# A change to a kernel

A Trainium2 kernel in raw Bass. Each change is traced through the code before it is run; then its result is given, and at the end why.

## The inputs

From the reference program:

~~~python
D_MODEL = 1024
BATCH = 1
SEQ = 1024
DEPTH = 1
DEC_BATCH = 8
DEC_SEQ = 16
PAST_LEN = 128
CHUNK = 64
EPS = 1e-6
NEG_INF = -1e30
GDN_HEADS = 4
GDN_DK = 128
GDN_DV = 128
GDN_CONV = 4
GDN_QK = GDN_HEADS * GDN_DK
GDN_V = GDN_HEADS * GDN_DV
GDN_CONV_CH = 2 * GDN_QK + GDN_V
SWA_HEADS = 4
SWA_KV_HEADS = 2
SWA_GROUP = SWA_HEADS // SWA_KV_HEADS
SWA_HD = 64
WINDOW = 128
WIN_CHUNKS = WINDOW // CHUNK
SWA_Q = SWA_HEADS * SWA_HD
SWA_KV = SWA_KV_HEADS * SWA_HD
SC_WIDTH = 256
SC_CONV = 3
MEM_TOKENS = 256
MEM_HEADS = 4
MEM_HD = D_MODEL // MEM_HEADS
D_FF = 2816
FFN_CONV = 3
IN_SIZES = (GDN_CONV_CH, GDN_V, GDN_HEADS, GDN_HEADS, SWA_Q, SWA_KV, SWA_KV, SC_WIDTH, SC_WIDTH, SC_WIDTH)
D_IN = GDN_CONV_CH + GDN_V + 2 * GDN_HEADS + SWA_Q + 2 * SWA_KV + 3 * SC_WIDTH
MIX_WIDTH = GDN_V + SWA_Q + SC_WIDTH
kernel_name = "hymba_gdn_swa_shortconv_streaming_step"
~~~

The reference program's inputs, by name, type and shape:

~~~text
x_prompt: float32 [1, 1024, 1024]
x_sample: float32 [8, 16, 1024]
mem_prompt: float32 [1, 256, 1024]
state_gdn: float32 [1, 8, 4, 128, 128]
state_gdn_conv: float32 [1, 8, 3, 1536]
cache_swa_k: float32 [1, 8, 128, 2, 64]
cache_swa_v: float32 [1, 8, 128, 2, 64]
state_sc_conv: float32 [1, 8, 2, 256]
cache_mem_k: float32 [1, 8, 256, 4, 256]
cache_mem_v: float32 [1, 8, 256, 4, 256]
state_ffn_conv: float32 [1, 8, 2, 5632]
norm_mix_g: float32 [1, 1024]
w_in: float32 [1, 1024, 3336]
w_gdn_conv: float32 [1, 4, 1536]
gdn_a_log: float32 [1, 4]
gdn_dt_bias: float32 [1, 4]
gdn_norm_g: float32 [1, 128]
swa_q_norm_g: float32 [1, 64]
swa_k_norm_g: float32 [1, 64]
swa_sinks: float32 [1, 4]
w_sc_conv: float32 [1, 3, 256]
w_o: float32 [1, 1024, 1024]
norm_mem_g: float32 [1, 1024]
mem_in_norm_g: float32 [1, 1024]
w_mq: float32 [1, 1024, 1024]
w_mk: float32 [1, 1024, 1024]
w_mv: float32 [1, 1024, 1024]
mem_q_norm_g: float32 [1, 256]
mem_k_norm_g: float32 [1, 256]
w_mo: float32 [1, 1024, 1024]
norm_ffn_g: float32 [1, 1024]
w_up: float32 [1, 1024, 5632]
w_ffn_conv: float32 [1, 3, 5632]
w_down: float32 [1, 2816, 1024]
~~~

## The kernel

This version passes the check below. Parts that the changes do not touch are left out, as marked.

~~~python
from contextlib import ExitStack
import concourse.bass as bass
from concourse import mybir
F32 = mybir.dt.float32
F32R = mybir.dt.float32r
ALU = mybir.AluOpType
ACT = mybir.ActivationFunctionType
AX = mybir.AxisListType
P = 128
D = 1024
KD = D // P
TP = 1024
NB, TB = 8, 16
TS = NB * TB
T = TP + TS
NT = T // P
PT = TP // P
NP = 3
TC = T // NP
# ... lines 20 to 30 left out
V_MIX, V_MEM, V_MIN, V_FFN, V_MQ, V_GN, V_SQ, V_SK, V_GC, V_SC, V_FC = 0, 8, 16, 24, 32, 34, 35, 36, 37, 85, 91
# ... lines 32 to 46 left out
class Ctx:
    def __init__(self, nc, stack):
        self.nc, self.stack = nc, stack
    def sb(self, name, shape, dt=F32, side="left"):
        return self.stack.enter_context(self.nc.sbuf_tensor(name, shape, dt, side=side))
    def psum(self, name, shape, dt=F32):
        return self.stack.enter_context(self.nc.psum_tensor(name, shape, dt))
    def sem(self, name):
        return self.stack.enter_context(self.nc.semaphore(name))
    def phase(self):
        return Phase(self.nc)
class Phase(Ctx):
    def __init__(self, nc):
        super().__init__(nc, ExitStack())
        self.open = None
        self.sems = []
    def sem(self, name):
        s = super().sem(name)
        self.sems.append(s)
        return s
# ... lines 67 to 83 left out
def setup(nc, C, A, ffn_old, ahead):
    with C.phase() as ph:
# ... lines 86 to 91 left out
        loaded, ffn_landed, ready, turned, ffn_turned, copied = (ph.sem(f"s0_{n}") for n in (
            "loaded", "ffn_landed", "ready", "turned", "ffn_turned", "copied"))
        pool_step = ph.sem("s0_pool_step")
        ident, ones = C.ident, C.ones
        block = ph.block()
# ... lines 97 to 114 left out
        def _(sp):
            ahead(sp, "first")
            for to, frm in table[:8]:
                sp.dma_start(to, frm).then_inc(loaded, 16)
            sp.wait_ge(loaded, 16 * (len(table) + len(vectors)))
            sp.sem_inc(ready, 1)
        @block.scalar
        def _(act):
            for to, frm in table[8:] + vectors:
                act.dma_start(to, frm).then_inc(loaded, 16)
            act.dma_start(ffn_rows[:], A["state_ffn_conv"][0].rearrange("b i c -> (b i) c")).then_inc(ffn_landed, 16)
            ahead(act, "rest")
        @block.gpsimd
        def _(pool):
            step = stepper(pool, pool_step)
            step(nc.gpsimd.memset(ones[:], 1.0))
            step(nc.gpsimd.memset(C.eps[:], EPS))
            same_block(nc, step, ident[:], ones, 0)
            pool.sem_inc(ready, 1)
        @block.tensor
        def _(pe):
            pe.wait_ge(ready, 2)
            nc.tensor.transpose(tp[:, 0:91], rows_a[:], ident[0:91, 0:91])
            nc.tensor.transpose(tp[:, 91:179], rows_b[:], ident[0:88, 0:88])
            nc.tensor.transpose(tp[:, 179:223], rows_c[:], ident[0:44, 0:44]).then_inc(turned, 1)
            pe.wait_ge(ffn_landed, 16)
            for n in range(2 * NF):
                ins = nc.tensor.transpose(ffn_banks[:, n // 22, n % 22, :], ffn_rows[:, P * n:P * n + P], ident[0:16, 0:16])
            ins.then_inc(ffn_turned, 1)
        @block.vector
        def _(dve):
            dve.wait_ge(turned, 1)
            nc.vector.tensor_copy(C.vec[:], tp[:, 0:V_ALL]).then_inc(copied, 1)
            dve.wait_ge(ffn_turned, 1)
            for i in range(2):
                nc.vector.tensor_copy(ffn_old[:, 22 * i:22 * i + 22, :], ffn_banks[:, i]).then_inc(copied, 1)
            dve.wait_ge(copied, 3)
# ... lines 152 to 188 left out
def norm_turn(nc, C, tag, src, n_tiles, gain_col, out, out_lo=None, landed=(), ahead=None, with_masks=False,
              sums=None, split_first=None, room=None):
    with C.phase() as ph:
        group = 3 if n_tiles % 3 == 0 else n_tiles
        ng = n_tiles // group
        W = group * P
        have_sums = sums is not None
        if not have_sums:
            squares = ph.sb(f"{tag}_squares", [P, D])
            sums = ph.sb(f"{tag}_sums", [P, n_tiles])
        root = ph.sb(f"{tag}_root", [P, n_tiles])
        inv = ph.sb(f"{tag}_inv", [P, n_tiles])
        if room is None:
            xn = ph.sb(f"{tag}_xn", [P, 2, group, D])
        else:
            xn = room[:, 0:2 * group * D].rearrange("p (i t d) -> p i t d", i=2, t=group)
        banks = ph.psum(f"{tag}_banks", [P, 4, 512])
        blocks = ph.sb("same_block", [P, 7, P]) if with_masks else None
        summed, rooted, inverted, scaled, turned, high, low = (
            ph.sem(f"{tag}_{n}") for n in ("summed", "rooted", "inverted", "scaled", "turned", "high", "low"))
        block = ph.block()
        @block.sync
        def _(sp):
            if ahead:
                ahead(sp)
        @block.gpsimd
        def _(pool):
            if with_masks:
                masks(nc, C, blocks, pool, ph.sem("mask_steps"))
            if split_first:
                split_first(nc, pool)
        @block.scalar
        def _(act):
            def factors(g):
# ... lines 223 to 232 left out
                nc.scalar.activation(root[:, ts], sums[:, ts], ACT.Sqrt, scale=1.0 / D, bias=C.eps[:, 0:1]
                                     ).then_inc(rooted, 1)
            def turned_out(g):
                for k in range(KD):
                    i = g * KD + k
                    act.wait_ge(turned, i + 1)
                    nc.scalar.activation(out[:, k, g * W:g * W + W], banks[:, i % 4, 0:W], ACT.Copy,
                                         scale=C.vec[:, gain_col + k:gain_col + k + 1]).then_inc(high, 1)
# ... lines 241 to 246 left out
        def _(dve):
            def scale(g):
                ts = slice(g * group, (g + 1) * group)
                dve.wait_ge(rooted, g + 1)
                nc.vector.reciprocal(inv[:, ts], root[:, ts]).then_inc(inverted, 1)
                dve.wait_ge(inverted, g + 1)
                if g >= 2:
                    dve.wait_ge(turned, KD * (g - 1))
                for t in range(g * group, (g + 1) * group):
                    nc.vector.tensor_scalar(xn[:, g % 2, t % group, :], src[:, t, :], inv[:, t:t + 1], None,
                                            ALU.mult).then_inc(scaled, 1)
            scale(0)
            for g in range(ng):
                if g + 1 < ng:
                    scale(g + 1)
                if out_lo is not None:
                    for k in range(KD):
                        i = g * KD + k
                        dve.wait_ge(high, i + 1)
                        nc.vector.scalar_tensor_tensor(
                            out_lo[:, k, g * W:g * W + W], banks[:, i % 4, 0:W], C.vec[:, gain_col + k:gain_col + k + 1],
                            out[:, k, g * W:g * W + W].bitcast(F32), ALU.mult, ALU.subtract).then_inc(low, 1)
        @block.tensor
        def _(pe):
            for i in range(ng * KD):
                g, k = divmod(i, KD)
                pe.wait_ge(scaled, group * (g + 1))
                if i >= 4:
                    pe.wait_ge(high if out_lo is None else low, i - 3)
                for j in range(group):
# ... lines 277 to 282 stand in the diff
        self.raw = C.sb(f"{tag}_w_raw", [P, self.RING, KD, P], side="right")
        self.hi, self.lo = (C.sb(f"{tag}_w_{n}", [P, 2, KD, P], F32R, side="right") for n in ("hi", "lo"))
        self.landed = [C.sem(f"{tag}_w_landed{r}") for r in range(self.RING)]
        self.high, self.split = C.sem(f"{tag}_w_high"), C.sem(f"{tag}_w_split")
        self.dram = w_dram.rearrange("(k p) c -> p k c", p=P)
        self.columns = columns
    def load(self, sp, n):
        at = 0
        for c0, width in self.columns[n]:
            sp.dma_start(self.raw[:, n % self.RING, :, at:at + width], self.dram[:, :, c0:c0 + width]
                         ).then_inc(self.landed[n % self.RING], 16)
            at += width
# ... lines 295 to 300 stand in the diff
            nc.gpsimd.tensor_copy(self.hi[:, n], self.raw[:, n]).then_inc(self.high, 1)
            pool.wait_ge(self.high, n + 1)
            nc.gpsimd.tensor_tensor(self.lo[:, n], self.raw[:, n], self.hi[:, n].bitcast(F32), ALU.subtract
                                    ).then_inc(self.split, 1)
    def wait(self, engine, n):
        parts = sum(len(self.columns[m]) for m in range(n % self.RING, n + 1, self.RING))
        engine.wait_ge(self.landed[n % self.RING], 16 * parts)
# ... lines 308 to 324 left out
def in_projection(nc, C, A, O, M, hi, lo, weights, spill):
    tiles = column_tiles()
    n_tiles = len(tiles)
    RING = weights.RING
# ... lines 329 to 335 left out
    with C.phase() as ph:
        w_hi, w_lo, high, split = weights.hi, weights.lo, weights.high, weights.split
# ... lines 338 to 346 left out
        banks = ph.psum("proj_banks", [P, 2 * NP, 512])
# ... lines 348 to 357 left out
        block = ph.block()
# ... lines 359 to 389 left out
        def _(pe):
# ... lines 391 to 397 left out
            def turn_state(m):
                W = 3 if m < 2 else 4
# ... lines 400 to 476 left out
        def _(pool):
            def store_state(m):
                W = 3 if m < 2 else 4
# ... lines 480 to 485 left out
            for pad in range(14):
                W = 3 if pad < 2 else 4
# ... lines 488 to 510 left out
        def _(dve):
            steps = 0
            def taps(W, pad, vec0, stride):
                nonlocal steps
                L = xp_len(W) - (W - 1)
# ... lines 516 to 528 left out
            def gather_tail(m):
                W = 3 if m < 2 else 4
# ... lines 531 to 535 left out
            def save_state(m):
                W = 3 if m < 2 else 4
# ... lines 538 to 580 left out
def column_norms(nc, C, tag, items, ahead=None, landed=None):
    RING = 4
    n_items = len(items)
    with C.phase() as ph:
        squares = ph.sb(f"{tag}_squares", [P, RING, T])
        logs = ph.sb(f"{tag}_logs", [P, n_items, T])
        banks = ph.psum(f"{tag}_sums", [P, 2 * NP, 512])
        squared_pool, squared_dve, summed, logged, rooted, normed = (ph.sem(f"{tag}_{n}") for n in (
# ... lines 589 to 598 left out
        block = ph.block()
        @block.sync
        def _(sp):
            if ahead:
                ahead(sp)
        @block.gpsimd
        def _(pool):
            if landed:
                pool.wait_ge(*landed)
            for n, mine in enumerate(by_pool):
                if mine:
                    square(nc.gpsimd, pool, n, squared_pool)
# ... lines 611 to 625 left out
        def _(act):
            for m in range(n_items):
                act.wait_ge(summed, through[m])
                bank = (m % 2) * NP
                nc.scalar.activation(logs[:, m, :].rearrange("p (n c) -> p n c", n=NP), banks[:, bank:bank + NP, 0:TC],
                                     ACT.Ln, scale=items[m][3], bias=C.eps[:, 0:1]).then_inc(logged, 1)
            for m in range(n_items):
                act.wait_ge(logged, m + 1)
                nc.scalar.activation(logs[:, m, :], logs[:, m, :], ACT.Exp, scale=-0.5).then_inc(rooted, 1)
        @block.vector
        def _(dve):
            if landed:
                dve.wait_ge(*landed)
            for n, pools in enumerate(by_pool):
                if not pools:
                    square(nc.vector, dve, n, squared_dve)
            for m in range(n_items):
                dve.wait_ge(rooted, m + 1)
                for x, out, gain in zip(items[m][0], items[m][1], items[m][4]):
                    nc.vector.scalar_tensor_tensor(out, x, gain, logs[:, m, :], ALU.mult, ALU.mult).then_inc(normed, 1)
# ... lines 646 to 650 left out
def gates(nc, C, M, scratch):
    with C.phase() as ph:
        raw, pos, neg, e, l = (ph.sb(f"gate_{n}", [P, NT, HEADS]) for n in ("raw", "pos", "neg", "e", "l"))
# ... lines 654 to 656 left out
        sums = ph.psum("gate_sums", [P, 2, NT, HEADS])
# ... lines 658 to 660 left out
        turned, act_step, dve_step, summed, gc_ready, gc_turned, gc_copied, gc_stored = (ph.sem(f"g_{n}") for n in (
            "turned", "act_step", "dve_step", "summed", "gc_ready", "gc_turned", "gc_copied", "gc_stored"))
        g, beta, up, tail, bu, gc = (M[n] for n in ("g", "beta", "up", "tail", "beta_up", "gc"))
        block = ph.block()
# ... lines 665 to 728 left out
def delta_net(nc, C, A, O, M, spill):
    q, kv, beta, tail, bu = M["q"], M["kv"], M["beta"], M["tail"], M["beta_up"]
    S_TILE, E_ALL = NT - 1, NT
# ... lines 732 to 735 left out
    def cols(e):
        t = tile_of(e)
        return slice(P * t, P * t + P)
    with C.phase() as ph:
# ... lines 740 to 751 left out
        X, XT = ph.sb("inv", [P, 2, HEADS, P]), ph.sb("inv_t", [P, 2, HEADS, P])
        ZT, on = (tri[:, 512 * i:512 * i + 512].rearrange("p (h c) -> p h c", h=HEADS) for i in range(2))
# ... lines 754 to 761 left out
        ss, root, inv = (ph.sb(f"out_{n}", [P, 2, HEADS]) for n in ("squares", "root", "inv"))
        banks = [ph.psum(f"gdn_bank_{n}", [P, HEADS, P]) for n in range(8)]
# ... lines 764 to 778 left out
        GROUPS = ((S_TILE, NT), (0, 4), (4, PT))
# ... lines 780 to 785 left out
        block = ph.block()
# ... lines 787 to 807 left out
        def _(pe):
# ... lines 809 to 874 left out
            def sample_ws(c):
                bank = banks[7 - 2 * c]
# ... lines 877 to 960 left out
            for e in range(1, E_ALL):
                more = e + 1 < E_ALL
# ... lines 963 to 1101 left out
        def _(pool):
# ... lines 1103 to 1115 left out
            def qk_mask(g):
                lo, hi = GROUPS[g]
# ... lines 1118 to 1189 left out
        def _(dve):
# ... lines 1191 to 1196 left out
            def compact(e):
# ... lines 1198 to 1200 left out
                bank = banks[e % 2]
# ... lines 1202 to 1221 left out
            def eliminate():
                L, Y = square(tri), square(sol)
                for j in range(B32 - 1):
                    below, done = B32 - 1 - j, j + 1
                    part = prod[:, 0:done * below].rearrange("p (c r) -> p c r", r=below)
# ... lines 1227 to 1229 left out
            def eliminate_sample():
# ... lines 1231 to 1233 left out
                for j in range(H - 1):
                    below, done = H - 1 - j, j + 1
                    part = prod[:, 0:2 * done * below].rearrange("p (b c r) -> p b c r", b=2, r=below)
# ... lines 1237 to 1330 left out
            for e in range(1, E_ALL):
                more = e + 1 < E_ALL
# ... lines 1333 to 1352 left out
def attention(nc, C, tag, scale, hide, sinks, scores, sample_scores, values, dest, loads=None, buffers=None,
              early=None, sample_copies=None, direct=None, before=None,
              inv_norm=None):
    slots, turned_parts, new_scores = sample_scores or (None, None, None)
    with C.phase() as ph:
# ... lines 1358 to 1369 left out
        block = ph.block()
# ... lines 1371 to 1374 left out
        def _(sp):
            if loads:
                loads(sp, B, s)
        @block.tensor
        def _(pe):
# ... lines 1380 to 1400 left out
            def turn(t):
                pe.wait_ge(s["normed"], t + 1)
                if t:
                    pe.wait_ge(s["turned_copied"], t)
                for half in range(2):
                    for h in range(HEADS):
                        ins = nc.tensor.transpose(t_bank[:, 4 * half + h, :], p[:, t % 2, h, P * half:P * half + P],
                                                  C.ident[:])
                ins.then_inc(s["turned"], 1)
# ... lines 1410 to 1435 left out
        def _(dve):
# ... lines 1437 to 1441 left out
            def maxima(t):
# ... lines 1443 to 1446 left out
                src = s_bank[:, i]
                if hide:
# ... lines 1449 to 1454 left out
                    src = p[:, i]
# ... lines 1456 to 1503 left out
        def _(act):
# ... lines 1505 to 1513 left out
            def exponentials(t):
# ... lines 1515 to 1519 left out
                src = p if hide else s_bank
                for h in range(HEADS):
                    nc.scalar.activation(p[:, i, h, :], src[:, i, h, :], ACT.Exp, bias=nm[:, i, h:h + 1],
                                         scale=factor[:, t, h:h + 1] if factor is not None else 1.0 if hide else scale,
# ... lines 1524 to 1553 left out
class WindowPast:
    def __init__(self, C, A):
        self.k, self.v = C.sb("swa_k_past", [P, NB, P]), C.sb("swa_v_past", [P, NB, P])
        self.landed = C.sem("swa_past_landed")
        self.A = A
    def load(self, sp):
        for to, name in ((self.k, "cache_swa_k"), (self.v, "cache_swa_v")):
            sp.dma_start(to[:], self.A[name][0].rearrange("b k h d -> k b (h d)")).then_inc(self.landed, 16)
def window_attention(nc, C, A, O, M, past, ahead):
# ... lines 1563 to 1576 left out
    def early_pe(pe, B, s, t_bank, o_bank):
        pe.wait_ge(B["landed"], 32)
        for n, group in enumerate(groups):
            if n == 2:
                pe.wait_ge(B["copied"], 2)
            bank = t_bank if n % 2 == 0 else o_bank
            for j, (what, t) in enumerate(group):
                src = B["kp"][:, t, :] if what == "kp" else (sk if what == "k" else sv)[:, 0, P * t:P * t + P]
# ... lines 1585 to 1588 left out
        for n, (to, frm) in enumerate(((B["kpT"][:, 0:4], t_bank[:, 0:4]), (B["kpT"][:, 4:8], t_bank[:, 4:8]),
                                       (B["v"][:, 0:8], o_bank[:]), (B["v"][:, 8], t_bank[:, 0]),
                                       (B["k_rows"][:], t_bank[:, 1:3]))):
# ... lines 1592 to 1634 left out
class RowWeights:
    RING = 3
    def __init__(self, C, tag, matrices, side="left"):
        self.raw = C.sb(f"{tag}_w_raw", [P, self.RING, D], side=side)
        self.landed = [C.sem(f"{tag}_w_landed{r}") for r in range(self.RING)]
        self.slices = [w[P * k:P * k + P, :] for w in matrices for k in range(KD)]
# ... lines 1641 to 1644 left out
    def load_first(self, sp):
        for i in range(self.RING):
            self.load(sp, i)
# ... lines 1648 to 1651 left out
    def wait(self, engine, i):
        engine.wait_ge(self.landed[i % self.RING], 16 * (i // self.RING + 1))
def memory_projections(nc, C, actT, weights, outs):
    SPLIT_RING = 3
    n_slices = len(weights.slices)
    with C.phase() as ph:
        w_hi, w_lo = (ph.sb(f"mkv_w_{n}", [P, SPLIT_RING, D], F32R) for n in ("hi", "lo"))
        a_hi, a_lo = (ph.sb(f"mkv_act_{n}", [P, KD, 2 * P], F32R) for n in ("hi", "lo"))
        banks = ph.psum("mkv_banks", [P, 8, 512])
        act_high, act_split, w_high, w_split, multiplied, copied = (ph.sem(f"mkv_{n}") for n in (
            "act_high", "act_split", "w_high", "w_split", "multiplied", "copied"))
        block = ph.block()
        @block.sync
        def _(sp):
            weights.load_rest(sp, w_split)
# ... lines 1667 to 1679 left out
        def _(act):
            nc.scalar.activation(a_hi[:], actT[:], ACT.Copy).then_inc(act_high, 1)
            for i in range(n_slices):
                weights.wait(act, i)
                if i >= SPLIT_RING:
                    act.wait_ge(multiplied, i - SPLIT_RING + 1)
                nc.scalar.activation(w_hi[:, i % SPLIT_RING, :], weights.at(i), ACT.Copy).then_inc(w_high, 1)
        @block.gpsimd
        def _(pool):
            for i in range(n_slices):
                pool.wait_ge(w_high, i + 1)
                nc.gpsimd.tensor_tensor(w_lo[:, i % SPLIT_RING, :], weights.at(i), w_hi[:, i % SPLIT_RING, :].bitcast(F32),
                                        ALU.subtract).then_inc(w_split, 1)
        @block.vector
        def _(dve):
            dve.wait_ge(act_high, 1)
            nc.vector.tensor_tensor(a_lo[:], actT[:], a_hi[:].bitcast(F32), ALU.subtract).then_inc(act_split, 1)
            for m, out in enumerate(outs):
                dve.wait_ge(multiplied, KD * (m + 1))
                for g in range(4):
                    nc.vector.tensor_copy(out[:, g // 2, 512 * (g % 2):512 * (g % 2) + 512], banks[:, 4 * m + g, :]
                                          ).then_inc(copied, 1)
def row_projection(nc, C, tag, actT, n_tiles, weights, out, sums, residual=None, loaded=False):
    A_RING, together = 4, 3
    with C.phase() as ph:
        w_hi, w_lo = ph.sb(f"{tag}_w_hi", [P, KD, D], F32R), ph.sb(f"{tag}_w_lo", [P, KD, D], F32R)
        a_hi, a_lo = (ph.sb(f"{tag}_act_{n}", [P, A_RING, KD, P], F32R) for n in ("hi", "lo"))
        banks = ph.psum(f"{tag}_banks", [P, 8, 512])
# ... lines 1708 to 1713 left out
        block = ph.block()
# ... lines 1715 to 1717 left out
        def _(sp):
            if not loaded:
                weights.load_first(sp)
            weights.load_rest(sp, w_split)
            for t, rows in enumerate(residual or ()):
                sp.dma_start(out[:, t, :], rows).then_inc(r_landed[t], 16)
# ... lines 1724 to 1748 left out
        def _(act):
            def act_hi_part(t):
                if t >= A_RING:
                    act.wait_ge(projected, 2 * (t - A_RING + 1))
                nc.scalar.activation(a_hi[:, t % A_RING], act_tile(t), ACT.Copy).then_inc(act_high, 1)
            act_hi_part(0)
            for k in range(KD):
                weights.wait(act, k)
                nc.scalar.activation(w_hi[:, k], weights.at(k), ACT.Copy).then_inc(w_high, 1)
                if k + 1 < together:
                    act_hi_part(k + 1)
            def sum_of_squares(t):
# ... lines 1761 to 1763 left out
                nc.scalar.activation(squares[:], out[:, t, :], ACT.Square, accum_out=sums[:, t:t + 1]).then_inc(summed, 1)
# ... lines 1765 to 1771 left out
        def _(pool):
            for k in range(KD):
                pool.wait_ge(w_high, k + 1)
                nc.gpsimd.tensor_tensor(w_lo[:, k], weights.at(k), w_hi[:, k].bitcast(F32), ALU.subtract
                                        ).then_inc(w_split, 1)
            for t in range(together, n_tiles):
                pool.wait_ge(act_high, t + 1)
                nc.gpsimd.tensor_tensor(a_lo[:, t % A_RING], act_tile(t), a_hi[:, t % A_RING].bitcast(F32), ALU.subtract
                                        ).then_inc(act_split_later, 1)
        @block.vector
        def _(dve):
            for t in range(together):
                dve.wait_ge(act_high, t + 1)
                nc.vector.tensor_tensor(a_lo[:, t], act_tile(t), a_hi[:, t].bitcast(F32), ALU.subtract
                                        ).then_inc(act_split_first, 1)
            for n in range(2 * n_tiles):
                t, half = divmod(n, 2)
                to = out[:, t, 512 * half:512 * half + 512]
                if residual and half == 0:
# ... lines 1791 to 1797 stand in the diff
        banks = ph.psum(f"{tag}_banks", [P, 2 * NP, 512])
# ... lines 1799 to 1812 stand in the diff
                pe.wait_ge(squared, n + 1)
                for t in range(NT):
                    ins = nc.tensor.matmul(sums[:, t, n // 2:n // 2 + 1], squares[:, n % 2, P * t:P * t + P], C.ones[:, 0:1],
                                           start=(n + t == 0), stop=(n % 2 == 1), skip_group_check=True)
                ins.then_inc(summed, 1)
            for n in range(n_tiles):
                pe.wait_ge(split, n + 1)
                if n >= 2:
# ... lines 1821 to 1826 stand in the diff
                                                   stop=(k == KD - 1 and i == 2))
                    ins.then_inc(projected, 1)
                if n:
                    sum_squares(n - 1)
            sum_squares(n_tiles - 1)
        @block.scalar
        def _(act):
            def weights_high(n):
                weights.wait(act, n)
# ... lines 1836 to 1841 stand in the diff
                    ins = nc.scalar.activation(out[:, n, TC * p:TC * p + TC], banks[:, (n % 2) * NP + p, 0:TC], ACT.Copy)
                ins.then_inc(freed, 1)
                if n + 2 < n_tiles:
                    weights_high(n + 2)
            act.wait_ge(summed, n_tiles)
# ... lines 1847 to 1857 stand in the diff
                nc.vector.tensor_tensor(squares[:, n % 2, :], out[:, n, :], out[:, n, :], ALU.mult).then_inc(squared, 1)
            dve.wait_ge(rooted, 1)
            nc.vector.reciprocal(inv_norm[:], root[:]).then_inc(inverted, 1)
            dve.wait_ge(inverted, 1)
def memory_kv(nc, C, A, O, kT, v):
    with C.phase() as st:
        rows = st.sb("mem_rows", [P, 2, D])
        landed = [st.sem(f"mem_landed{t}") for t in range(2)]
        weights = RowWeights(st, "mkv", (A["w_mk"][0], A["w_mv"][0]))
        def load_rows(sp):
            for t in range(2):
                sp.dma_start(rows[:, t, :], A["mem_prompt"][0, P * t:P * t + P, :]).then_inc(landed[t], 16)
            weights.load_first(sp)
        mT = st.sb("mem_t", [P, KD, MEM])
        norm_turn(nc, C, "nm", rows, 2, V_MIN, mT, landed=landed, ahead=load_rows)
        k = rows
        memory_projections(nc, C, mT, weights, (k, v))
        with C.phase() as ph:
            squares = ph.sb("mk_squares", [P, 256])
            sums, root, inv = (ph.sb(f"mk_{n}", [P, 2 * HEADS]) for n in ("sums", "root", "inv"))
            banks = ph.psum("mk_turned", [P, 4, 512])
            summed, rooted, inverted, normed, turned, copied = (ph.sem(f"mk_{n}") for n in (
# ... lines 1880 to 1883 left out
            def _(sp):
                sp.dma_start(O["p_mem_v"][0, 0].rearrange("(t p) h d -> p t (h d)", p=P), v[:]).then_inc(stored, 16)
                sp.wait_ge(normed, 2 * HEADS)
                sp.dma_start(O["p_mem_k"][0, 0].rearrange("(t p) h d -> p t (h d)", p=P), k[:]).then_inc(stored, 16)
                sp.wait_ge(stored, 32)
            @block.scalar
            def _(act):
                for n in range(2 * HEADS):
                    t, h = divmod(n, HEADS)
                    if n:
                        act.wait_ge(summed, n)
                    nc.scalar.activation(squares[:], k[:, t, 256 * h:256 * h + 256], ACT.Square,
                                         accum_out=sums[:, n:n + 1]).then_inc(summed, 1)
                act.wait_ge(summed, 2 * HEADS)
                nc.scalar.activation(root[:], sums[:], ACT.Sqrt, scale=1.0 / 256, bias=C.eps[:, 0:1]).then_inc(rooted, 1)
            @block.vector
            def _(dve):
                dve.wait_ge(rooted, 1)
                nc.vector.reciprocal(inv[:], root[:]).then_inc(inverted, 1)
                dve.wait_ge(inverted, 1)
# ... lines 1904 to 1908 left out
                for n in range(4):
                    dve.wait_ge(turned, n + 1)
# ... lines 1911 to 1913 left out
            def _(pe):
                pe.wait_ge(normed, 2 * HEADS)
                for n in range(4):
                    for j in range(2):
                        for t in range(2):
                            f = 2 * n + j
                            ins = nc.tensor.transpose(banks[:, n, 256 * j + P * t:256 * j + P * t + P],
                                                      k[:, t, P * f:P * f + P], C.ident[:])
                    ins.then_inc(turned, 1)
def memory_attention(nc, C, A, qT, inv_norm, kT, v, attnT):
# ... lines 1924 to 1998 left out
    def sample_copies(dve, B, s, o_bank):
        for m in range(HEADS * NB):
# ... lines 2001 to 2003 left out
            nc.vector.tensor_tensor(B["kbT"][:, m % 2], o_bank[:, 4 * (m % 2):4 * (m % 2) + 4, :].rearrange(
                "p (j k) c -> p j (k c)", j=2), over(C.vec[:, V_MQ:V_MQ + 2], MEM), ALU.mult).then_inc(B["k_copied"], 1)
# ... lines 2006 to 2029 left out
    attention(nc, C, "ma", 1.0 / 16, False, None, scores, None, values, dest, loads, buffers, None, sample_copies,
              {"scores": sample_scores, "clear": clear, "masks": masks}, None, inv_norm)
class FfnWeights:
    def __init__(self, C, A):
        self.raw = C.sb("up_raw", [P, 2, KD, P])
        self.d_raw = C.sb("down_raw", [P, D])
        self.hi, self.lo = (C.sb(f"up_{n}", [P, 2, KD, P], F32R) for n in ("hi", "lo"))
        self.high, self.split = ([C.sem(f"f_{n}_{s}") for s in "gv"] for n in ("w_high", "split"))
        self.w_up = A["w_up"][0].rearrange("(k p) c -> p k c", p=P)
        self.w_down = A["w_down"][0]
        self.w_landed = [C.sem(f"f_w_landed_{s}") for s in "gv"]
        self.d_landed = C.sem("f_d_landed")
    def load_up(self, sp, s, f):
# ... lines 2043 to 2052 stand in the diff
    def load_first(self, sp):
        self.load_up(sp, 0, 0)
        self.load_up(sp, 1, 0)
        self.load_down(sp, 0)
def ffn(nc, C, A, O, h, hi, lo, old, weights):
    W = 3
    L = xp_len(W)
    LY = L - (W - 1)
    NG = 2 * NT
    with C.phase() as ph:
        raw, d_raw, w_landed, d_landed = weights.raw, weights.d_raw, weights.w_landed, weights.d_landed
# ... lines 2064 to 2074 stand in the diff
                "up", "evacuated", "padded", "tailed", "tap0", "conv"))
        d_split, d_high, silued, gated, a_high, a_ready, down, added, conv_step, zeroed = (
            ph.sem(f"f_{n}") for n in ("d_split", "d_high", "silued", "gated", "a_high", "a_ready", "down",
                                       "added", "conv_step", "zeroed"))
        turned, copied = ph.sem("f_turned"), ph.sem("f_copied")
        G, V = 0, 1
        LAST = NG * (NF - 1)
        row_slots = [(raw[0:18].rearrange("p s k c -> p (s k c)"), 4)] + [(y[0:18, s], 2) for s in (G, V)] + [
            (xp[0:18, s], 2) for s in (G, V)]
        slot_of = [(b, j) for b, (_, n) in enumerate(row_slots) for j in range(n)][:2 * NF // 4]
        block = ph.block()
        def cycles(engine, body):
            body(0, True, 0, True)
            body(1, True, 1, True)
            with engine.Fori(2, NF - 1) as f:
                body(f, True, 2, True)
            body(NF - 1, True, 2, False)
# ... lines 2092 to 2097 stand in the diff
                        sp.wait_ge(split[s], f)
                        weights.load_up(sp, s, f)
                    sp.wait_ge(d_split, f)
# ... lines 2101 to 2122 left out
        def _(pe):
            def project(s, f, before):
                pe.wait_ge(split[s], f + 1)
                if before and s == V:
                    pe.wait_ge(evacuated[V], f)
                if s == G and before >= 2:
                    pe.wait_ge(added, NG * (f - 1) - 2)
# ... lines 2130 to 2135 stand in the diff
                            n += 1
                    ins.then_inc(up[s], 1)
            def turn_rows(m):
                if m >= 3:
                    pe.wait_ge(copied, m - 2)
                for j in range(4):
                    s, i = divmod(4 * m + j, NF)
                    ins = nc.tensor.transpose(banks[0:18, NP + m % 3, P * j:P * j + P], tails[:, s, i, :], C.ident[:])
                ins.then_inc(turned, 1)
            def body(f, now, before, more):
                if now:
                    project(G, f, before)
                    project(V, f, before)
                else:
                    for s in (G, V):
# ... lines 2151 to 2153 left out
                if before:
                    pe.wait_ge(evacuated[G], f + 1 if now else NF)
                    pe.wait_ge(a_ready, f)
                    pe.wait_ge(d_split, f)
                    for n in range(NG):
                        t, half = divmod(n, 2)
                        bank = banks[:, d_bank[n % 5], :]
# ... lines 2161 to 2171 left out
        def _(act):
            def weights_high(s, f, before):
                act.wait_ge(w_landed[s], 16 * (f + 1))
                if before:
                    act.wait_ge(up[s], NP * f)
                nc.scalar.activation(w_hi[:, s], raw[:, s], ACT.Copy).then_inc(w_high[s], 1)
            def evacuate(s, f, before):
# ... lines 2179 to 2181 left out
                for p in range(NP):
                    act.wait_ge(up[s], NP * f + p + 1)
# ... lines 2184 to 2195 left out
            def body(f, now, before, more):
# ... lines 2197 to 2200 left out
                if before:
                    act.wait_ge(conv[G], f)
                    nc.scalar.activation(y[:, G, 0:LY], y[:, G, 0:LY], ACT.Silu).then_inc(silued, 1)
# ... lines 2204 to 2206 left out
                    nc.scalar.activation(d_hi[:], d_raw[:], ACT.Copy).then_inc(d_high, 1)
                    act.wait_ge(gated, f)
                    nc.scalar.activation(a_hi[:], a[:], ACT.Copy).then_inc(a_high, 1)
                if now:
                    evacuate(G, f, before)
                    first_tap(G, f, before)
# ... lines 2213 to 2218 stand in the diff
                act.wait_ge(conv[s], NF)
            for m, (b, j) in enumerate(slot_of):
                act.wait_ge(turned, m + 1)
                nc.scalar.activation(row_slots[b][0][:, 512 * j:512 * j + 512], banks[0:18, NP + m % 3, :], ACT.Copy
# ... lines 2223 to 2228 stand in the diff
                pool.wait_ge(w_high[s], f + 1)
                nc.gpsimd.tensor_tensor(w_lo[:, s], raw[:, s], w_hi[:, s].bitcast(F32), ALU.subtract).then_inc(split[s], 1)
            def pads(s, f, before):
# ... lines 2232 to 2241 left out
            def body(f, now, before, more):
                if now and before:
                    weights_low(V, f, before)
                if before:
                    pool.wait_ge(d_high, f)
                    nc.gpsimd.tensor_tensor(d_lo[:], d_raw[:], d_hi[:].bitcast(F32), ALU.subtract).then_inc(d_split, 1)
# ... lines 2248 to 2256 left out
        def _(dve):
# ... lines 2258 to 2267 left out
            def body(f, now, before, more):
                if before:
# ... lines 2270 to 2275 left out
                    nc.vector.tensor_tensor(a[:, 0:TP], y[:, G, 0:TP], y[:, V, 0:TP], ALU.mult)
                    nc.vector.tensor_tensor(seqs(a[:, TP:T]), xp_sample(y[:, G, :], W, 0, TB), xp_sample(y[:, V, :], W, 0, TB),
                                            ALU.mult).then_inc(gated, 1)
                    dve.wait_ge(a_high, f)
                    nc.vector.tensor_tensor(a_lo[:], a[:], a_hi[:].bitcast(F32), ALU.subtract).then_inc(a_ready, 1)
                if now:
                    taps(G, f)
                if before:
                    for n in range(NG):
                        t, half = divmod(n, 2)
                        to = h[:, t, 512 * half:512 * half + 512]
                        dve.wait_ge(down, NG * (f - 1) + n + 1)
# ... lines 2288 to 2293 stand in the diff
        C = Ctx(nc, stack)
        C.ident, C.ones, C.pair_ones = (C.sb(n, [P, P]) for n in ("ident", "ones", "pair_ones"))
        C.upto, C.after = C.sb("upto", [P, 2, P]), C.sb("after", [P, 2, P])
        C.block_mask = C.sb("block_mask", [P, P])
        C.upto_pairs, C.hide = C.sb("upto_pairs", [P, 2, 64]), C.sb("hide", [P, 3, 256])
        C.vec, C.k_gain = C.sb("vec", [P, V_ALL]), C.sb("k_gain", [P, 256])
        C.seq_mask = C.sb("seq_mask", [P, NB])
        C.h_sums = C.sb("h_sums", [P, NT])
        C.a_log, C.dt_bias, C.sinks, C.eps = (C.sb(n, [P, 4]) for n in ("a_log", "dt_bias", "sinks", "eps"))
        C.state_stored, C.window_stored, C.memory_stored, C.y_stored = (
            C.sem(f"{n}_stored") for n in ("state", "window", "memory", "y"))
        C.conv_stored, C.ffn_rows_stored = ([C.sem(f"{n}_stored{i}") for i in range(2)] for n in ("conv", "ffn_rows"))
        C.gc_landed = C.sem("gc_landed")
        C.spilled, C.spill_landed = [C.sem(f"spilled{i}") for i in range(2)], C.sem("spill_landed")
# ... lines 2308 to 2315 left out
        with ExitStack() as first:
# ... lines 2317 to 2322 left out
            with C.phase() as ph:
# ... lines 2324 to 2331 left out
                xn_hi, xn_lo = (ph.sb(f"x_{n}", [P, KD, T], F32R) for n in ("hi", "lo"))
                norm_turn(nc, C, "nx", x_rows, NT, V_MIX, xn_hi, xn_lo, landed=x_landed, with_masks=True,
                          room=C.mixT[:].rearrange("p k t -> p (k t)"),
                          split_first=weights.split_first)
# ... lines 2336 to 2349 left out
            with C.phase() as ph:
                past = WindowPast(ph, A)
                def ahead(sp):
                    load_spilled(sp)
                    past.load(sp)
                late_norms(nc, C, M, ahead)
                window_attention(nc, C, A, O, M, past, w_o.load_first)
        h = stack.enter_context(nc.sbuf_tensor("h", [P, NT, D], F32))
        row_projection(nc, C, "wo", C.mixT, NT, w_o, h, C.h_sums, residual=x_tiles, loaded=True)
        mix.close()
        attn = ExitStack()
        with ExitStack() as second:
            kT = second.enter_context(nc.sbuf_tensor("mem_k_t", [P, KD, MEM], F32))
            v = second.enter_context(nc.sbuf_tensor("mem_v", [P, 2, D], F32))
            memory_kv(nc, C, A, O, kT, v)
# ... lines 2365 to 2375 stand in the diff
            row_projection(nc, C, "mo", attnT, NT, RowWeights(ph, "mo", (A["w_mo"][0],)), h, C.h_sums)
# ... lines 2377 to 2384 stand in the diff
        "gdn_a_log", "gdn_dt_bias", "gdn_norm_g", "swa_q_norm_g", "swa_k_norm_g", "swa_sinks", "w_sc_conv", "w_o",
        "norm_mem_g", "mem_in_norm_g", "w_mq", "w_mk", "w_mv", "mem_q_norm_g", "mem_k_norm_g", "w_mo",
        "norm_ffn_g", "w_up", "w_ffn_conv", "w_down"]
# ... lines 2388 to 2393 left out
def kernel(**inputs):
# ... lines 2395 to 2400 left out
    for name in _INS:
        a = _np.ascontiguousarray(inputs[name])
        arrays[f"in_{name}"] = a
        A[name] = nc.dram_tensor(f"in_{name}", a.shape, _mybir.dt.from_np(a.dtype), kind="ExternalInput").ap()
# ... lines 2405 to 2409 left out
~~~

## The check

Each version is built for the chip and then run in the instruction-level simulator with its race detector on. The run must end, and the outputs must be finite and agree with the reference within bounds. A version can fail by a data race, a semaphore race, a deadlock, NaN or inf, wrong values, a read of memory that it has not written, or a refusal by the build. The simulator fills memory that was never written with NaN and refuses most reads of bytes that still belong to an earlier tile. The race detector takes semaphore waits and drains, with what follows from them, as order. Queue order serves between TensorE's matmuls and transposes, except in the row-tile case below; on another engine it does not order a compute instruction's write after an earlier compute instruction's read, whatever the distance. It also counts as data races, when nothing orders them, two engines on one PSUM bank and 32-partition quadrant, reads included; two matmuls from different row tiles of one tiling mode into one bank and quadrant; and two Pool instructions in which different Q7 cores both read or both write the same 16 partitions, the cores being counted from each operand's start partition. A wait on an engine's compute instruction covers its earlier compute instructions. Most reads of SBUF or PSUM bytes last written under another tensor's name are refused, padding included.

## Change 1, to the kernel above

~~~diff
--- before.py
+++ after.py
@@ -277,6 +277,68 @@
                     ins = nc.tensor.transpose(banks[:, i % 4, j * P:j * P + P], xn[:, g % 2, j, k * P:k * P + P],
                                               C.ident[:])
                 ins.then_inc(turned, 1)
+class NormParts:
+    GROUP, RING = 3, 4
+    def __init__(self, nc, C, ph, tag, src, sums, gain_col, hi, lo, xn, banks):
+        self.nc, self.C, self.src, self.sums, self.gain_col = nc, C, src, sums, gain_col
+        self.hi, self.lo, self.banks = hi, lo, banks
+        self.xn = xn.rearrange("p (i t d) -> p i t d", i=2, t=self.GROUP)
+        self.root, self.inv = (ph.sb(f"{tag}_{n}", [P, NT]) for n in ("root", "inv"))
+        self.rooted, self.inverted, self.scaled, self.turned, self.high, self.low = (
+            ph.sem(f"{tag}_{n}") for n in ("rooted", "inverted", "scaled", "turned", "high", "low"))
+    def factors(self):
+        self.nc.scalar.activation(self.root[:], self.sums[:], ACT.Sqrt, scale=1.0 / D, bias=self.C.eps[:, 0:1]
+                                  ).then_inc(self.rooted, 1)
+    def inverse(self, dve):
+        dve.wait_ge(self.rooted, 1)
+        self.nc.vector.reciprocal(self.inv[:], self.root[:]).then_inc(self.inverted, 1)
+        dve.wait_ge(self.inverted, 1)
+    def scale(self, dve, g):
+        if g >= 2:
+            dve.wait_ge(self.turned, KD * (g - 1))
+        for j in range(self.GROUP):
+            t = g * self.GROUP + j
+            self.nc.vector.tensor_scalar(self.xn[:, g % 2, j, :], self.src[:, t, :], self.inv[:, t:t + 1], None, ALU.mult
+                                         ).then_inc(self.scaled, 1)
+    def part(self, i):
+        g, k = divmod(i, KD)
+        return k, slice(g * TC, g * TC + TC), self.banks[i % self.RING][:, 0:TC], self.C.vec[:, self.gain_col + k:self.gain_col + k + 1]
+    def turn(self, pe, i):
+        g, k = divmod(i, KD)
+        pe.wait_ge(self.scaled, self.GROUP * (g + 1))
+        if i >= self.RING:
+            pe.wait_ge(self.low, i - self.RING + 1)
+        for j in range(self.GROUP):
+            ins = self.nc.tensor.transpose(self.banks[i % self.RING][:, j * P:j * P + P], self.xn[:, g % 2, j, k * P:k * P + P],
+                                           self.C.ident[:])
+        ins.then_inc(self.turned, 1)
+    def high_part(self, act, i):
+        k, cols, bank, gain = self.part(i)
+        act.wait_ge(self.turned, i + 1)
+        self.nc.scalar.activation(self.hi[:, k, cols], bank, ACT.Copy, scale=gain).then_inc(self.high, 1)
+    def low_part(self, dve, i):
+        k, cols, bank, gain = self.part(i)
+        dve.wait_ge(self.high, i + 1)
+        self.nc.vector.scalar_tensor_tensor(self.lo[:, k, cols], bank, gain, self.hi[:, k, cols].bitcast(F32), ALU.mult,
+                                            ALU.subtract).then_inc(self.low, 1)
+    def on_scalar(self, act):
+        for i in range(NP * KD):
+            self.high_part(act, i)
+    def on_vector(self, dve):
+        self.inverse(dve)
+        self.scale(dve, 0)
+        for i in range(NP * KD):
+            if i % KD == KD // 2 and i // KD + 1 < NP:
+                self.scale(dve, i // KD + 1)
+            self.low_part(dve, i)
+    def before_product(self, pe, p, k):
+        if p == 0 and k == 0:
+            for i in range(KD):
+                self.turn(pe, i)
+        i = KD * p + k + KD // 2
+        if KD <= i < NP * KD:
+            self.turn(pe, i)
+        pe.wait_ge(self.low, KD * p + k + 1)
 class FeatureWeights:
     RING = 2
     def __init__(self, C, tag, w_dram, columns):
@@ -295,6 +357,14 @@
     def load_first(self, sp):
         for n in range(self.RING):
             self.load(sp, n)
+    def high_first(self, nc, act, n):
+        self.wait(act, n)
+        nc.scalar.activation(self.hi[:, n], self.raw[:, n], ACT.Copy).then_inc(self.high, 1)
+    def low_parts(self, nc, pool, n_tiles):
+        for n in range(n_tiles):
+            pool.wait_ge(self.high, n + 1)
+            nc.gpsimd.tensor_tensor(self.lo[:, n % 2], self.raw[:, n % self.RING], self.hi[:, n % 2].bitcast(F32), ALU.subtract
+                                    ).then_inc(self.split, 1)
     def split_first(self, nc, pool):
         for n in range(2):
             self.wait(pool, n)
@@ -1791,7 +1861,7 @@
                     dve.wait_ge(r_landed[t], 16)
                 dve.wait_ge(projected, n + 1)
                 nc.vector.tensor_tensor(to, to, banks[:, n % 8, :], ALU.add).then_inc(freed, 1)
-def query_projection(nc, C, tag, hi, lo, weights, n_tiles, out, inv_norm):
+def query_projection(nc, C, tag, src, src_sums, gain_col, hi, lo, weights, n_tiles, out, inv_norm):
     RING = weights.RING
     with C.phase() as ph:
         w_hi, w_lo, high, split = weights.hi, weights.lo, weights.high, weights.split
@@ -1799,14 +1869,22 @@
         squares = ph.sb(f"{tag}_squares", [P, 2, T])
         root = ph.sb(f"{tag}_root", [P, NT, HEADS])
         sums = ph.psum(f"{tag}_sums", [P, NT, HEADS])
+        more = ph.psum(f"{tag}_more", [P, 512])
+        norm = NormParts(nc, C, ph, f"{tag}_norm", src, src_sums, gain_col, hi, lo,
+                         out[:].rearrange("p k t -> p (k t)")[:, KD * T - 6 * D:KD * T],
+                         [banks[:, NP + p, :] for p in range(NP)] + [more[:]])
         projected, freed, squared, summed, rooted, inverted = (ph.sem(f"{tag}_{n}") for n in (
             "projected", "freed", "squared", "summed", "rooted", "inverted"))
         block = ph.block()
         @block.sync
         def _(sp):
+            weights.load_first(sp)
             for n in range(RING, n_tiles):
                 sp.wait_ge(split, n - RING + 1)
                 weights.load(sp, n)
+        @block.gpsimd
+        def _(pool):
+            weights.low_parts(nc, pool, n_tiles)
         @block.tensor
         def _(pe):
             def sum_squares(n):
@@ -1821,6 +1899,8 @@
                     pe.wait_ge(freed, n - 1)
                 for p in range(NP):
                     for k in range(KD):
+                        if n == 0:
+                            norm.before_product(pe, p, k)
                         for i, (w, x) in enumerate(((w_hi, hi), (w_hi, lo), (w_lo, hi))):
                             ins = nc.tensor.matmul(banks[:, (n % 2) * NP + p, 0:TC], w[:, n % 2, k, :],
                                                    x[:, k, TC * p:TC * p + TC], start=(k == 0 and i == 0),
@@ -1836,6 +1916,10 @@
                 if n >= 2:
                     act.wait_ge(projected, NP * (n - 1))
                 nc.scalar.activation(w_hi[:, n % 2], weights.raw[:, n % RING], ACT.Copy).then_inc(high, 1)
+            norm.factors()
+            weights.high_first(nc, act, 0)
+            norm.on_scalar(act)
+            weights.high_first(nc, act, 1)
             for n in range(n_tiles):
                 for p in range(NP):
                     act.wait_ge(projected, NP * n + p + 1)
@@ -1847,11 +1931,8 @@
             nc.scalar.activation(root[:], sums[:], ACT.Sqrt, scale=1.0 / 256, bias=C.eps[:, 0:1]).then_inc(rooted, 1)
         @block.vector
         def _(dve):
+            norm.on_vector(dve)
             for n in range(n_tiles):
-                if n + 2 < n_tiles:
-                    dve.wait_ge(high, n + 3)
-                    nc.vector.tensor_tensor(w_lo[:, n % 2], weights.raw[:, n % RING], w_hi[:, n % 2].bitcast(F32),
-                                            ALU.subtract).then_inc(split, 1)
                 dve.wait_ge(freed, n + 1)
                 if n >= 2:
                     dve.wait_ge(summed, n - 1)
@@ -2043,10 +2124,11 @@
         sp.dma_start(self.raw[:, s], self.w_up[:, :, bass.ds(P * f + FF * s, P)]).then_inc(self.w_landed[s], 16)
     def load_down(self, sp, f):
         sp.dma_start(self.d_raw[:], self.w_down[bass.ds(P * f, P), :]).then_inc(self.d_landed, 16)
-    def split_first(self, nc, pool):
+    def high_first(self, nc, act, s):
+        act.wait_ge(self.w_landed[s], 16)
+        nc.scalar.activation(self.hi[:, s], self.raw[:, s], ACT.Copy).then_inc(self.high[s], 1)
+    def low_first(self, nc, pool):
         for s in range(2):
-            pool.wait_ge(self.w_landed[s], 16)
-            nc.gpsimd.tensor_copy(self.hi[:, s], self.raw[:, s]).then_inc(self.high[s], 1)
             pool.wait_ge(self.high[s], 1)
             nc.gpsimd.tensor_tensor(self.lo[:, s], self.raw[:, s], self.hi[:, s].bitcast(F32), ALU.subtract
                                     ).then_inc(self.split[s], 1)
@@ -2064,11 +2146,14 @@
         w_hi, w_lo, w_high, split = weights.hi, weights.lo, weights.high, weights.split
         d_hi, d_lo = ph.sb("down_hi", [P, D], F32R), ph.sb("down_lo", [P, D], F32R)
         xp = ph.sb("ffn_conv_in", [P, 2, L])
-        y = ph.sb("ffn_conv_out", [P, 2, LY + 2])
+        room = ph.sb("ffn_room", [P, 6 * D])
+        y = room[:, 0:2 * (LY + 2)].rearrange("p (s c) -> p s c", s=2)
         a = ph.sb("ffn_gated", [P, T])
         a_hi, a_lo = ph.sb("gated_hi", [P, T], F32R), ph.sb("gated_lo", [P, T], F32R)
         tails = ph.sb("ffn_tails", [P, 2, NF, 18])
         banks = ph.psum("ffn_banks", [P, 8, 512])
+        norm = NormParts(nc, C, ph, "nf", h, C.h_sums, V_FFN, hi, lo, room[:],
+                         [banks[:, n, :] for n in (3, 4, 5, 7)])
         d_bank = (2, 6, 7, 0, 1)
         up, evacuated, padded, tailed, tap0, conv = (
             [ph.sem(f"f_{n}_{s}") for s in "gv"] for n in (
@@ -2092,6 +2177,7 @@
             body(NF, False, 2, False)
         @block.sync
         def _(sp):
+            weights.load_first(sp)
             def body(f, now, before, more):
                 if now and before:
                     for s in (G, V):
@@ -2130,6 +2216,8 @@
                 for p in range(NP):
                     n = 0
                     for k in range(KD):
+                        if s == G and not before:
+                            norm.before_product(pe, p, k)
                         for wt, x in ((w_hi, hi), (w_hi, lo), (w_lo, hi)):
                             ins = nc.tensor.matmul(banks[:, NP * s + p, 0:TC], wt[:, s, k, :], x[:, k, TC * p:TC * p + TC],
                                                    start=(n == 0), stop=(n == 3 * KD - 1))
@@ -2213,6 +2301,10 @@
                     if more:
                         weights_high(G, f + 1, True)
                     evacuate(V, f, before)
+            norm.factors()
+            weights.high_first(nc, act, 0)
+            norm.on_scalar(act)
+            weights.high_first(nc, act, 1)
             cycles(act, body)
             for s in (G, V):
                 act.wait_ge(split[s], NF)
@@ -2223,6 +2315,7 @@
                                      ).then_inc(copied, 1)
         @block.gpsimd
         def _(pool):
+            weights.low_first(nc, pool)
             nc.gpsimd.memset(xp[:, :, 0:W - 1], 0.0).then_inc(zeroed, 1)
             pool.wait_ge(zeroed, 1)
             def weights_low(s, f, before):
@@ -2288,6 +2381,7 @@
                         if before >= 2:
                             dve.wait_ge(added, NG * (f - 2) + n + 1)
                         nc.vector.tensor_tensor(to, to, banks[:, d_bank[n % 5], :], ALU.add).then_inc(added, 1)
+            norm.on_vector(dve)
             cycles(dve, body)
 def program(nc, A, O):
     with ExitStack() as stack:
@@ -2365,11 +2459,9 @@
             with C.phase() as ph:
                 hn_hi, hn_lo = (ph.sb(f"hn_{n}", [P, KD, T], F32R, side="right") for n in ("hi", "lo"))
                 weights = FeatureWeights(ph, "mq", A["w_mq"][0], [[(P * n, P)] for n in range(KD)])
-                norm_turn(nc, C, "nh", h, NT, V_MEM, hn_hi, hn_lo, ahead=weights.load_first, sums=C.h_sums,
-                          split_first=weights.split_first)
                 qT = second.enter_context(nc.sbuf_tensor("mem_q_t", [P, KD, T], F32))
                 inv_norm = second.enter_context(nc.sbuf_tensor("mem_q_inv_norm", [P, NT, HEADS], F32))
-                query_projection(nc, C, "mq", hn_hi, hn_lo, weights, KD, qT, inv_norm)
+                query_projection(nc, C, "mq", h, C.h_sums, V_MEM, hn_hi, hn_lo, weights, KD, qT, inv_norm)
             attnT = attn.enter_context(nc.sbuf_tensor("mem_attn_t", [P, KD, T], F32, side="right"))
             memory_attention(nc, C, A, qT, inv_norm, kT, v, attnT)
         with C.phase() as ph:
@@ -2377,8 +2469,6 @@
         attn.close()
         hi, lo = (C.sb(f"h_{n}", [P, KD, T], F32R) for n in ("hi", "lo"))
         weights = FfnWeights(C, A)
-        norm_turn(nc, C, "nf", h, NT, V_FFN, hi, lo, ahead=weights.load_first, sums=C.h_sums,
-                          split_first=weights.split_first)
         ffn(nc, C, A, O, h, hi, lo, ffn_old, weights)
 _INS = ["x_prompt", "x_sample", "mem_prompt", "state_gdn", "state_gdn_conv", "cache_swa_k", "cache_swa_v",
         "state_sc_conv", "cache_mem_k", "cache_mem_v", "state_ffn_conv", "norm_mix_g", "w_in", "w_gdn_conv",
~~~

### Trace

1. Hunks in order.
- `NormParts` is new: `root`, `inv`, six semaphores, four bank views, and `xn` inside a caller's buffer.
- `FeatureWeights` gains `high_first` (Scalar) and `low_parts` (Pool).
- `query_projection` gains PSUM `more`, `norm` with `xn` in the tail of `out`, `load_first`, a Pool block and norm work on PE, Scalar and Vector. The Vector split of weights goes.
- `FfnWeights.split_first` becomes `high_first` plus `low_first`.
- `ffn` gets `room` (6*D), with `y` a view of it; `norm` uses banks 3, 4, 5, 7.
- `program` drops two `norm_turn` calls.

2. PSUM count. In the query phase, `banks` is 6 banks, `sums` (36 floats) is one and `more` is one, so 8 of 8. In `ffn` the 8 stay as they were.

3. SBUF space. In `ffn`, `room` is 24576 bytes against 2*1170*4 = 9360 for `y` before, taking LY+2 as 1170 (`xp_len` is not printed). The sum is:
- h 36864 and hi/lo 73728, making 110592;
- raw 8192, d_raw 4096, hi/lo 16384, making 139264;
- d_hi/d_lo 8192, making 147456;
- xp 9360 and room 24576, making 181392;
- a 4608 and a_hi/a_lo 9216, making 195216;
- tails 2*22*18*4 = 3168, making 198384;
- root and inv 72, making 198456.

The printed constants are 9728 (vec counted as 223 columns) and `ffn_old` is 44*16*4 = 2816, making 211000. The Trainium skill's SBUF page gives about 208 KiB usable, 212992, so about 1.9 KiB remains. Padding of the few small tensors takes less. Lines 2308 to 2315 are left out, and anything else persistent there is unknown. The query phase stands at about 210.5 KB and grows by only 72 bytes, so a limit of that size is already met. The printed lines fit.

4. Norm chain on PE, first trips. Does `turn(4)` wait on something behind it? `before_product(0,0)` issues turns 0..7. `turn(0)` waits `scaled` 3, given by `scale(0)` after `inverse`. `turn(4)` waits `low >= 1`; low 0 needs high 1, which needs turned 1. All of these come ahead of it, and turns 5..7 need low 2..4. Vector at i=4 runs `scale(1)`, which has no turned wait, and then low 4. No cycle here.

5. Middle trips. At p=0, k=4, i=8: `turn(8)` waits `scaled` 6, which `scale(1)` gives, and low 5. At k=7 `turn(11)` waits low 8. Vector at i=12 runs `scale(2)`, which waits `turned >= 8`. Turns 0..7 have been issued, and that also clears xn slot 0 of its PE readers. `turn(12)` waits low 9, and low 8 needs only turn 8. `turn(16)`, at p=1, k=4, waits scaled 9 and low 13; `scale(2)` precedes low 12 on Vector. Last, `turn(23)` is at p=2, k=3; k=4 gives i=24, which the bound excludes. The final wait is low 24. The counts close.

6. Ring of four banks. Does `turn(i)` overwrite a bank still being read? It waits low >= i-3, so low i-4 is complete, and that waited on high i-4. Scalar reads bank i+1 while Vector reads bank i, so the banks differ. Products of p=0..2 go to banks 0..2 in both callers, and the transposes never land there. Their bit clearing is per bank, so the open accumulation in 0..2 survives. Query n=1 writes 3..5 and `project(V,0)` writes 3..5, both after low 24. Bank 7's first down product is later still.

7. Operands hi and lo. `pe.wait_ge(self.low, KD*p+k+1)` covers column block p of row k: `part` gives g = p and columns 384*g, matching `TC * p`. Low implies high, so both operands are written. `scalar_tensor_tensor` has one PSUM input and one SBUF input, the legal form by the Trainium skill's PSUM page.

8. xn inside `out`. The tail begins at 9216-6144 = 3072. Rows n=0 and 1 end at 2304; row 2 covers 2304..3456 and overlaps. Scalar writes row 2 after `projected` 7, a PE instruction issued after all turns, and a wait covers earlier ones. Vector's writes to xn are ordered through `scaled` and PE. It closes.

9. y inside `room`. `first_tap(G, f, before)` follows `evacuate(G, ...)`, whose loop waits `up[s]` up to 3. Is up 1 enough? Turns 12..23 come after up 1, so it would not be. The loop reaches up 3 at p=2, and the last turn precedes that p's k=4 product. So `y` is written after every xn read. Pool's printed memset is on `xp`; lines 2232 to 2241 and 2248 to 2256 are left out. The name stays `ffn_room` for all writers and readers.

10. Weights in the query phase. Scalar: factors, high 0, 24 high parts, high 1. PE n=0 waits split 1, which Pool gives after high 1; neither needs PE. High tile 1 comes after the norm, and PE needs split 2 only at n=1. `weights_high(2)` waits projected 3, hence split 1, so `hi[0]` is free of PE and of Pool's subtract. Pool's n=2 write of `lo[0]` waits high 3, which follows projected 3. `raw` slot 0 reloads at split 1, after both readers. Each of `high` and `split` now has one incrementing engine. Pool's landed wait is reached through Scalar's.

11. Waits in the removed Vector block. Vector no longer touches w_lo; its remaining waits in the loop over n are `freed` and `summed`. Nothing there relied on high.

12. FFN start. Sync issues `load_first`, then cycles; a reload waits `split[s] >= f`. Scalar `high_first(0)`, Pool `low_first` s=0, then `project(G,0,0)` runs. Pool blocks on high[1], which comes after `on_scalar`; PE's norm part needs nothing further from Pool. `project(V)` then gets split[V]. `not before` holds only for body(0). Pool's `xp` memset after `low_first` is merely delayed.

13. Vector write after its own read of h. The scale instructions read h, and later `added` writes h. Queue order alone would not serve, but Vector waits `down` from PE, which waited `scaled` 9. Ordered.

14. Names. `mq_norm_root` differs from `mq_root`, and `nf_` from `f_`. `h_sums` comes from the preceding `row_projection`. `inverse` waits `rooted` before reading root, and `inverted` before `scale` reads inv.

15. Weighing. No fault was found in the printed lines. The riskiest new access is `y` over `xn` in `ffn_room`, closed by `act.wait_ge(up[s], NP * f + p + 1)` through p=2 before `first_tap`. The remaining doubt is the FFN space margin of about 1.9 KiB with some allocations unseen. The forecast is a pass.

Verdict before the run: it passes the check (chance of passing: 82 in 100).

### Result

The version passed the check. It also gave the right result on a Trainium2 chip.

## Why change 1 passed

A near version failed with a semaphore race:

~~~text
SemaphoreRace: SP (I-7686) waits for semaphore $112 mq_w_split >= 2, which can be met by Pool (I-7700) (incremented it to 2) and also by DVE (I-8700) (incremented it to 3): on hardware the wait may pass after either.
~~~

From that version to this one:

~~~diff
--- before.py
+++ after.py
@@ -361,8 +361,8 @@
         self.wait(act, n)
         nc.scalar.activation(self.hi[:, n], self.raw[:, n], ACT.Copy).then_inc(self.high, 1)
-    def low_first(self, nc, pool):
-        for n in range(2):
+    def low_parts(self, nc, pool, n_tiles):
+        for n in range(n_tiles):
             pool.wait_ge(self.high, n + 1)
-            nc.gpsimd.tensor_tensor(self.lo[:, n], self.raw[:, n], self.hi[:, n].bitcast(F32), ALU.subtract
+            nc.gpsimd.tensor_tensor(self.lo[:, n % 2], self.raw[:, n % self.RING], self.hi[:, n % 2].bitcast(F32), ALU.subtract
                                     ).then_inc(self.split, 1)
     def split_first(self, nc, pool):
@@ -1885,5 +1885,5 @@
         @block.gpsimd
         def _(pool):
-            weights.low_first(nc, pool)
+            weights.low_parts(nc, pool, n_tiles)
         @block.tensor
         def _(pe):
@@ -1934,8 +1934,4 @@
             norm.on_vector(dve)
             for n in range(n_tiles):
-                if n + 2 < n_tiles:
-                    dve.wait_ge(high, n + 3)
-                    nc.vector.tensor_tensor(w_lo[:, n % 2], weights.raw[:, n % RING], w_hi[:, n % 2].bitcast(F32),
-                                            ALU.subtract).then_inc(split, 1)
                 dve.wait_ge(freed, n + 1)
                 if n >= 2:
~~~

The place most easily broken is `split`, which two waits count: `sp.wait_ge(split, n - RING + 1)`, which guards the reload of a raw slot, and PE's `pe.wait_ge(split, n + 1)`, which guards its read of a low slot. The rule behind the message is that an increment which a wait does not count must be ordered after that wait or after the increments that it counts.

In the near version Pool's `low_first` gave increments 1 and 2, and Vector gave the third after `dve.wait_ge(high, n + 3)`. Scalar's third `high` waits `projected` 3, and PE's first tile waits only `split` 1. So nothing placed Pool's second subtract before Vector's: SP's `mq_w_split >= 2` could be met by Pool (I-7700) or DVE (I-8700). On hardware, SP might then reload raw slot 1 while Pool still reads it.

Here `low_parts(nc, pool, n_tiles)` makes every increment on Pool, each behind `pool.wait_ge(self.high, n + 1)`, and Vector's split is gone. All `high` increments are Scalar's. The slots agree: `self.lo[:, n % 2]`, `self.raw[:, n % self.RING]`.

The kernel before the change also had Pool split tiles 0 and 1 and Vector the rest, but `split_first` ran inside `norm_turn`, whose phase closed before `query_projection` began. Merging the two phases removed that boundary.

The trace in hindsight. The forecast was right. Step 10 decided it: "Each of `high` and `split` now has one incrementing engine", which is the difference from the near version. Recounted: turn 8 at p=0, k=4 waits `low` 5; turn 23 falls at p=2, k=3; the FFN space sum is 211000 bytes against about 208 KiB.

Step 9 rested on the left-out body of `first_tap`, and step 3 on an unprinted `xp_len` and on lines 2308 to 2315. The pass settles that space sufficed and that the checker saw no race of `y` with `xn`; the chip run gave the right result.

To carry over. When two phases are merged, check each semaphore that was raised by one engine in the first and another in the second: without the phase boundary, give all its increments to compute instructions of one engine, or order the later ones after the earlier ones or after the waits that count those.
